# A change to a kernel

A Trainium2 kernel in Tile. Each change is traced through the code before it is run; then its result is given, and at the end why.

## The inputs

From the reference program:

~~~python
D_MODEL = 1024
BATCH = 1
SEQ = 2048
DEPTH = 1
DEC_BATCH = 8
DEC_SEQ = 16
PAST_LEN = 256
CHUNK = 64
WINDOW = 128
N_WIN_CHUNKS = WINDOW // CHUNK
ATTN_WIDTH = D_MODEL // 2
N_HEADS = 8
HEAD_DIM = ATTN_WIDTH // N_HEADS
N_KV_HEADS = 2
GQA_GROUP = N_HEADS // N_KV_HEADS
Q_DIM = N_HEADS * HEAD_DIM
KV_DIM = N_KV_HEADS * HEAD_DIM
POOL_WIDTH = D_MODEL - ATTN_WIDTH
POOL_WINDOWS = (2, 4, 8, 16)
N_POOL_GROUPS = len(POOL_WINDOWS)
POOL_GROUP_DIM = POOL_WIDTH // N_POOL_GROUPS
POOL_HIST = max(POOL_WINDOWS) - 1
IN_PROJ_DIM = Q_DIM + 2 * KV_DIM + POOL_WIDTH
D_FF = 4 * D_MODEL
PLE_DIM = 256
RMS_EPS = 1e-6
kernel_name = "hymba_swa_sink_pool_stream_step"
_drawn_inputs = setup_inputs
def setup_inputs(seed: int = 0) -> dict:
    key = jax.random.key(seed)
    ks = jax.random.split(key, 24)
    f32 = jnp.float32
    def nrm(k, shape, scale=1.0):
        return jax.random.normal(k, shape, f32) * scale
    def gain(k, shape):
        return 1.0 + 0.05 * jax.random.normal(k, shape, f32)
    return {
        "x_prompt": nrm(ks[0], (BATCH, SEQ, D_MODEL)),
        "x_sample": nrm(ks[1], (DEC_BATCH, DEC_SEQ, D_MODEL)),
        "cache_k": nrm(ks[2], (DEPTH, DEC_BATCH, WINDOW, N_KV_HEADS, HEAD_DIM)),
        "cache_v": nrm(ks[3], (DEPTH, DEC_BATCH, WINDOW, N_KV_HEADS, HEAD_DIM)),
        "state_pool": nrm(ks[4], (DEPTH, DEC_BATCH, POOL_HIST, POOL_WIDTH)),
        "p_prompt": nrm(ks[5], (DEPTH, BATCH, SEQ, PLE_DIM)),
        "p_sample": nrm(ks[6], (DEPTH, DEC_BATCH, DEC_SEQ, PLE_DIM)),
        "ln_mix": gain(ks[7], (DEPTH, D_MODEL)),
        "w_in": nrm(ks[8], (DEPTH, D_MODEL, IN_PROJ_DIM), D_MODEL ** -0.5),
        "attn_sinks": nrm(ks[9], (DEPTH, N_HEADS), 0.5),
        "g_attn_out": gain(ks[10], (DEPTH, ATTN_WIDTH)),
        "w_pool": nrm(ks[11], (DEPTH, N_POOL_GROUPS, POOL_GROUP_DIM, POOL_GROUP_DIM), POOL_GROUP_DIM ** -0.5),
        "pool_scale": 0.5 + 0.05 * jax.random.normal(ks[12], (DEPTH, POOL_WIDTH), f32),
        "g_pool_out": gain(ks[13], (DEPTH, POOL_WIDTH)),
        "w_out": nrm(ks[14], (DEPTH, D_MODEL, D_MODEL), D_MODEL ** -0.5),
        "ln_ffn": gain(ks[15], (DEPTH, D_MODEL)),
        "w_up": nrm(ks[16], (DEPTH, D_MODEL, D_FF), D_MODEL ** -0.5),
        "w_down": nrm(ks[17], (DEPTH, D_FF, D_MODEL), D_FF ** -0.5),
        "ln_ple": gain(ks[18], (DEPTH, D_MODEL)),
        "w_ple_gate": nrm(ks[19], (DEPTH, D_MODEL, D_MODEL), D_MODEL ** -0.5),
        "w_ple_proj": nrm(ks[20], (DEPTH, PLE_DIM, D_MODEL), PLE_DIM ** -0.5),
        "ln_final": gain(ks[21], (D_MODEL,)),
    }
def setup_inputs(seed=0):
    import zlib
    import numpy as np
    out = dict(_drawn_inputs(seed))
    spreads = {}
    factors = {'attn_sinks': 8.0, 'ln_ple': 25.7}
    for name, (base, spread) in spreads.items():
        noise = np.random.default_rng([zlib.crc32(name.encode()), seed]).standard_normal(out[name].shape)
        drawn = base * np.exp(spread * noise) if base else spread * noise
        out[name] = __import__('jax').numpy.asarray(drawn.astype(out[name].dtype))
    for name, factor in factors.items():
        out[name] = (out[name] * factor).astype(out[name].dtype)
    return out
~~~

## The kernel

This version passes the check below.

~~~python
from contextlib import ExitStack
import concourse.bass as bass
import concourse.tile as tile
from concourse import mybir
from concourse._compat import with_exitstack
F32 = mybir.dt.float32
F32R = mybir.dt.float32r
AF = mybir.ActivationFunctionType
ALU = mybir.AluOpType
AX = mybir.AxisListType
PSUM = bass.MemoryType.PSUM
DRAM = bass.MemoryType.DRAM
P = 128
D = 1024
KT = D // P
SEQ = 2048
NSTREAM = 8
TDEC = 16
NSAMP = NSTREAM * TDEC
NTOK = SEQ + NSAMP
BLOCKS = [384, 384, 384, 384, 384, 256]
STARTS = [sum(BLOCKS[:i]) for i in range(len(BLOCKS))]
SUPER = [(0, 1), (2, 3), (4, 5)]
NMAX = max(BLOCKS)
NQT = 4
NG = 4
HIST = 15
POOL_W = (2, 4, 8, 16)
WINDOW = 128
FT = 32
FCH = 2
EPS = 1e-6
NEG = -1.0e30
NKEY = WINDOW + TDEC
C_GMIX, C_GFFN, C_GPLE, C_GFIN, C_GOUT = 0, 8, 16, 24, 32
C_PSC = 40
C_SINK = 44
C_SINKC = 52
C_W = 53
@with_exitstack
def hymba_step(ctx: ExitStack, tc: tile.TileContext, ins, outs):
    nc = tc.nc
    (xT, pT, ckT, cv, spT, w_in, w_out, w_up, w_down, w_gate, w_ple, w_pool, cvec, cshape) = ins
    (yT, k_out, v_out, pool_p_out, pool_s_out) = outs
    def xblk(t, k, b):
        o = STARTS[b] * k * P
        return t[o : o + P * k * BLOCKS[b]].rearrange("(p k n) -> p k n", p=P, k=k)
    const = ctx.enter_context(tc.tile_pool(name="const", bufs=1))
    wp = ctx.enter_context(tc.tile_pool(name="wp", bufs=3))
    xhl = ctx.enter_context(tc.tile_pool(name="xhl", bufs=2))
    xa = ctx.enter_context(tc.tile_pool(name="xa", bufs=1))
    tmp = ctx.enter_context(tc.tile_pool(name="tmp", bufs=3))
    dram = ctx.enter_context(tc.tile_pool(name="dram", bufs=1, space=DRAM))
    pst = ctx.enter_context(tc.tile_pool(name="pst", bufs=2, space=PSUM))
    nc.scalar.preload_act_table_set("natural_log_exp_and_others")
    cv_sb = const.tile([P, C_W], F32, name="cv_sb")
    nc.sync.dma_start(out=cv_sb, in_=cvec)
    mask = const.tile([P, 256], F32, name="mask")
    ident = const.tile([P, P], F32, name="ident")
    invc = const.tile([P, NG, 16], F32, name="invc")
    ones = const.tile([P, P], F32, name="ones")
    eps_t = const.tile([P, 1], F32, name="eps_t")
    nc.vector.memset(ones, 1.0)
    nc.vector.memset(eps_t, EPS)
    x1d = [dram.tile([P, KT, n], F32, name=f"x1d{b}") for b, n in enumerate(BLOCKS)]
    PS_BUFS = {"mm": 3, "sc": 2, "tr": 2, "pv": 1}
    def ps_tile(tag, nm):
        return pst.tile([P, 512], F32, tag=tag, name=nm, bufs=PS_BUFS[tag])
    RING = ("mm", "sc", "tr", "mm", "sc", "tr", "mm", "pv")
    ring = [0]
    def ps_ring(nm):
        ring[0] += 1
        return ps_tile(RING[ring[0] % 8], nm)
    cnt = [0]
    def load_w(src, ktiles, width=P, raw_bufs=3, hl_bufs=3, tag="w", pool=None):
        pool = pool or wp
        raw = pool.tile([P, ktiles, width], F32, tag=tag + "r", name="wraw", bufs=raw_bufs)
        nc.sync.dma_start(out=raw, in_=src)
        hi = pool.tile([P, ktiles, width], F32R, tag=tag + "h", name="whi", bufs=hl_bufs)
        lo = pool.tile([P, ktiles, width], F32R, tag=tag + "l", name="wlo", bufs=hl_bufs)
        nc.scalar.copy(out=hi, in_=raw)
        cnt[0] += 1
        eng = nc.vector if cnt[0] % 2 else nc.gpsimd
        eng.tensor_tensor(out=lo, in0=raw, in1=hi.bitcast(F32), op=ALU.subtract)
        return hi, lo
    def mm3(ps, whl, xs, first=True, last=True):
        n = len(xs)
        hi, lo = whl
        for i, (wsel, (xh, xl)) in enumerate(xs):
            nc.tensor.matmul(ps, lhsT=wsel(hi), rhs=xh, start=first and i == 0, stop=False)
            nc.tensor.matmul(ps, lhsT=wsel(lo), rhs=xh, start=False, stop=False)
            nc.tensor.matmul(ps, lhsT=wsel(hi), rhs=xl, start=False, stop=last and i == n - 1)
    def ks(xt, N, kk):
        return [((lambda t, k=k: t[:, k, :]), (xt[0][:, k, :N], xt[1][:, k, :N])) for k in kk]
    def split(src, hi, lo, lo_eng):
        nc.scalar.copy(out=hi, in_=src)
        lo_eng.tensor_tensor(out=lo, in0=src, in1=hi.bitcast(F32), op=ALU.subtract)
    class SumSq:
        def __init__(self, n):
            self.n = n
            self.acc = tmp.tile([P, NMAX], F32, tag="sqa", name="sqa", bufs=3)
            self.first = True
        def add(self, ap, c0=0):
            n = ap.shape[-1]
            o = self.acc[:, c0 : c0 + n]
            if self.first:
                nc.scalar.activation(out=o, in_=ap, func=AF.Square)
                self.first = False
            else:
                t = tmp.tile([P, NMAX], F32, tag="sqt", name="sqt", bufs=2)[:, :n]
                nc.scalar.activation(out=t, in_=ap, func=AF.Square)
                nc.gpsimd.tensor_tensor(out=o, in0=o, in1=t, op=ALU.add)
        def rstd(self, dim, pstile):
            n = self.n
            ps = pstile[:, :n]
            nc.tensor.matmul(ps, lhsT=ones, rhs=self.acc[:, :n], start=True, stop=True)
            y = tmp.tile([P, NMAX], F32, tag="rs", name="rs_y", bufs=3)[:, :n]
            u = tmp.tile([P, NMAX], F32, tag="rt", name="rs_u", bufs=1)[:, :n]
            nc.scalar.activation(out=u, in_=ps, func=AF.Ln, scale=1.0 / dim, bias=eps_t)
            nc.scalar.activation(out=y, in_=u, func=AF.Exp, scale=-0.5)
            nc.vector.scalar_tensor_tensor(out=u, in0=ps, scalar=EPS * dim, in1=y, op0=ALU.add, op1=ALU.mult)
            nc.vector.scalar_tensor_tensor(out=u, in0=u, scalar=-0.5 / dim, in1=y, op0=ALU.mult, op1=ALU.mult)
            nc.vector.scalar_tensor_tensor(out=y, in0=u, scalar=1.5, in1=y, op0=ALU.add, op1=ALU.mult)
            return y
    def norm_split(src, g, rs, hi, lo, n, eng):
        t = tmp.tile([P, NMAX], F32, tag="xn", name="xn", bufs=3)[:, :n]
        nc.vector.scalar_tensor_tensor(out=t, in0=src, scalar=cv_sb[:, g : g + 1], in1=rs, op0=ALU.mult, op1=ALU.mult)
        split(t, hi, lo, eng)
    def hl_tile(nm, pool=xhl):
        h = pool.tile([P, KT, NMAX], F32R, tag="xh", name=nm + "h")
        l = pool.tile([P, KT, NMAX], F32R, tag="xl", name=nm + "l")
        return h, l
    with tc.tile_pool(name="pa", bufs=2) as pa:
        nsink = pa.tile([P, 9], F32, name="nsink", bufs=1)
        wpool_h = pa.tile([P, NG, P], F32R, name="wpool_h", bufs=1)
        wpool_l = pa.tile([P, NG, P], F32R, name="wpool_l", bufs=1)
        NVP = 7
        vph = [pa.tile([P, 192], F32R, name=f"vph{i}", bufs=1) for i in range(NVP)]
        vpl = [pa.tile([P, 192], F32R, name=f"vpl{i}", bufs=1) for i in range(NVP)]
        ext = pa.tile([P, NG, HIST + NMAX], F32, name="ext", bufs=1)
        state = {}
        def consts():
            nc.sync.dma_start(out=mask, in_=cshape[:, 0:256])
            nc.sync.dma_start(out=ident, in_=cshape[:, 256:384])
            nc.sync.dma_start(out=invc, in_=cshape[:, 384:448].rearrange("p (g j) -> p g j", g=NG))
            wpool_raw = pa.tile([P, NG, P], F32, tag="at", name="wpool_raw")
            nc.sync.dma_start(out=wpool_raw, in_=w_pool)
            split(wpool_raw, wpool_h, wpool_l, nc.gpsimd)
            nc.vector.tensor_scalar(
                out=nsink, in0=cv_sb[:, C_SINK : C_SINK + 9], scalar1=-1.0, scalar2=None, op0=ALU.mult
            )
            for t in vph + vpl:
                nc.gpsimd.memset(t[:, 64:128].bitcast(F32), 0.0)
            nc.gpsimd.memset(ext[:, :, 0:HIST], 0.0)
        def pool_mix(b, src, S, L, col, first):
            st_b = state[b]
            mh, ml = st_b["mx"]
            for g, w in enumerate(POOL_W):
                s = src[:, g]
                cur = s
                step = 1
                while step < w:
                    nxt = pa.tile([P, HIST + NMAX], F32, tag="pt", name="pt", bufs=2)
                    ln = L + w - 2 * step
                    st = HIST - (w - 2 * step)
                    dst = nxt[:, : S * (HIST + L)].rearrange("p (s l) -> p s l", s=S)
                    nc.gpsimd.tensor_tensor(
                        out=dst[:, :, st : st + ln],
                        in0=cur[:, :, st : st + ln],
                        in1=cur[:, :, st - step : st - step + ln],
                        op=ALU.add,
                    )
                    cur = dst
                    step *= 2
                n = S * L
                dt = tmp.tile([P, NMAX], F32, tag="xn", name="dt", bufs=3)[:, :n]
                dv = dt.rearrange("p (s l) -> p s l", s=S)
                nc.vector.scalar_tensor_tensor(
                    out=dv, in0=cur[:, :, HIST : HIST + L], scalar=1.0 / w, in1=s[:, :, HIST : HIST + L],
                    op0=ALU.mult, op1=ALU.subtract,
                )
                if first:
                    h16 = pa.tile([P, 16], F32, tag="h16", name="h16", bufs=1)
                    nc.vector.tensor_tensor(out=h16, in0=cur[:, 0, HIST : HIST + 16], in1=invc[:, g], op=ALU.mult)
                    nc.vector.tensor_tensor(out=dt[:, 0:16], in0=h16, in1=s[:, 0, HIST : HIST + 16], op=ALU.subtract)
                dh = pa.tile([P, NMAX], F32R, tag="dh", name="dh", bufs=1)[:, :n]
                dl = pa.tile([P, NMAX], F32R, tag="dl", name="dl", bufs=1)[:, :n]
                split(dt, dh, dl, nc.vector)
                ps = ps_tile("mm", "ps_b")[:, :n]
                mm3(ps, (wpool_h, wpool_l), [(lambda t: t[:, g, :], (dh, dl))])
                bt = tmp.tile([P, NMAX], F32, tag="xn", name="bt", bufs=3)[:, :n]
                nc.scalar.activation(out=bt, in_=ps, func=AF.Copy, scale=cv_sb[:, C_PSC + g : C_PSC + g + 1])
                st_b["sqb"][col].add(bt, col)
                go = C_GOUT + 4 + g
                mhk, mlk = mh[:, 4 + g, col : col + n], ml[:, 4 + g, col : col + n]
                nc.scalar.activation(out=mhk, in_=bt, func=AF.Copy, scale=cv_sb[:, go : go + 1])
                nc.vector.scalar_tensor_tensor(
                    out=mlk, in0=bt, scalar=cv_sb[:, go : go + 1], in1=mhk.bitcast(F32),
                    op0=ALU.mult, op1=ALU.subtract,
                )
        def put_a(b, po, c):
            st_b = state[b]
            mh, ml = st_b["mx"]
            sq = st_b["sqa"]
            t = pa.tile([P, NQT, P], F32, tag="at", name="at")
            nc.scalar.activation(out=t, in_=po, func=AF.Square)
            nc.gpsimd.tensor_tensor(out=t[:, 0:2, :], in0=t[:, 0:2, :], in1=t[:, 2:4, :], op=ALU.add)
            nc.gpsimd.tensor_tensor(out=sq.acc[:, c : c + P], in0=t[:, 0, :], in1=t[:, 1, :], op=ALU.add)
            a = pa.tile([P, NQT, P], F32, tag="at", name="ag")
            gb = cv_sb[:, C_GOUT : C_GOUT + NQT].unsqueeze(2).to_broadcast([P, NQT, P])
            nc.vector.tensor_tensor(out=a, in0=po, in1=gb, op=ALU.mult)
            split(a, mh[:, 0:NQT, c : c + P], ml[:, 0:NQT, c : c + P], nc.gpsimd)
        def attn_tile(b, i):
            st_b = state[b]
            gt = STARTS[b] // P + i
            q0 = i * P
            qh, ql = st_b["q"]
            kh, kl = st_b["k"]
            first = gt == 0
            J = (1,) if first else (0, 1)
            c0 = 128 if first else 0
            nk = 256 - c0
            st = pa.tile([P, 4, 8], F32, tag="st", name="st")
            rmax, negm, den, esk = (st[:, j, :] for j in range(4))
            pt = []
            for kv in range(2):
                r = slice(kv * 64, kv * 64 + 64)
                pm = pa.tile([P, NQT, 256], F32, tag="pm", name="pm")
                pt.append(pm)
                for pr in range(2):
                    ps = ps_tile("sc", "ps_sc").rearrange("p (j k) -> p j k", j=2)
                    for j in range(2):
                        t = pr * 2 + j
                        o = ps[:, j, :nk]
                        kk = slice(q0 + c0, q0 + 256)
                        qq = slice(q0, q0 + 128)
                        nc.tensor.matmul(o, lhsT=qh[r, t, qq], rhs=kh[r, kk], start=True, stop=False)
                        nc.tensor.matmul(o, lhsT=ql[r, t, qq], rhs=kh[r, kk], start=False, stop=False)
                        nc.tensor.matmul(o, lhsT=qh[r, t, qq], rhs=kl[r, kk], start=False, stop=True)
                    for j in range(2):
                        t = pr * 2 + j
                        h = kv * 4 + t
                        nc.vector.tensor_tensor_reduce(
                            out=pm[:, t, :nk], in0=ps[:, j, :nk], in1=mask[:, c0:256], scale=1.0, scalar=NEG,
                            op0=ALU.add, op1=ALU.max, accum_out=rmax[:, h : h + 1],
                        )
                h4 = slice(kv * 4, kv * 4 + 4)
                nc.vector.scalar_tensor_tensor(
                    out=negm[:, h4], in0=rmax[:, h4], scalar=-0.125, in1=nsink[:, h4], op0=ALU.mult, op1=ALU.min
                )
                nc.vector.tensor_tensor(
                    out=esk[:, h4], in0=negm[:, h4], in1=nsink[:, h4], op=ALU.subtract
                )
                nc.scalar.activation(out=esk[:, h4], in_=esk[:, h4], func=AF.Exp)
                for t in range(4):
                    h = kv * 4 + t
                    nc.scalar.activation(
                        out=pm[:, t, :nk], in_=pm[:, t, :nk], func=AF.Exp, scale=0.125, bias=negm[:, h : h + 1],
                        accum_out=den[:, h : h + 1],
                    )
                nc.vector.tensor_tensor(out=den[:, h4], in0=den[:, h4], in1=esk[:, h4], op=ALU.add)
                nc.vector.reciprocal(out=den[:, h4], in_=den[:, h4])
                for t in range(4):
                    h = kv * 4 + t
                    nc.gpsimd.tensor_scalar(
                        out=pm[:, t, :nk], in0=pm[:, t, :nk], scalar1=den[:, h : h + 1], scalar2=1.0,
                        op0=ALU.mult, op1=ALU.mult,
                    )
            po = ps_tile("pv", "ps_pv")
            nmm = 2 * len(J) * 3
            n = 0
            for kv in range(2):
                for j in J:
                    tp = ps_tile("tr", "ps_tr").rearrange("p (t q) -> p t q", t=NQT)
                    for t in range(4):
                        nc.tensor.transpose(tp[:, t, :], pt[kv][:, t, j * 128 - c0 : j * 128 - c0 + 128], ident)
                    ph = pa.tile([P, NQT, P], F32R, tag="ph", name="ph")
                    pl = pa.tile([P, NQT, P], F32R, tag="pl", name="pl")
                    split(tp, ph, pl, nc.vector)
                    vi = (gt - 1 + j) % NVP
                    vh = vph[vi][:, kv * 64 : kv * 64 + 128]
                    vl = vpl[vi][:, kv * 64 : kv * 64 + 128]
                    for aa, bb in ((vh, ph), (vl, ph), (vh, pl)):
                        nc.tensor.matmul(po, lhsT=aa, rhs=bb, start=n == 0, stop=n == nmm - 1)
                        n += 1
            put_a(b, po.rearrange("p (t q) -> p t q", t=NQT), q0)
        def attn_sample(b, c):
            st_b = state[b]
            qbd, cvs, kf, vT = st_b["samp"]
            rm = pa.tile([P, 4, NSTREAM], F32, name="rm", bufs=1)
            sv = nsink[:, 8:9]
            po = [ps_tile(tg, "ps_spv").rearrange("p (t q) -> p t q", t=NQT) for tg in ("pv", "mm")]
            for s in range(NSTREAM):
                ps = ps_tile("sc", "ps_ssc")
                o = ps[:, :NKEY]
                kc = pa.tile([P, NKEY], F32, tag="kc", name="kc")
                new = slice(c + s * TDEC, c + (s + 1) * TDEC)
                nc.sync.dma_start(out=kc[:, 0:WINDOW], in_=ckT[:, s, :])
                nc.gpsimd.tensor_copy(out=kc[:, WINDOW:NKEY], in_=kf[:, new])
                nc.tensor.matmul(o, lhsT=qbd[:, s, :], rhs=kc, start=True, stop=True)
                mx, ng, dn, ek = (rm[:, i, s : s + 1] for i in range(4))
                nc.vector.tensor_reduce(out=mx, in_=o, axis=AX.X, op=ALU.max)
                nc.vector.tensor_scalar(out=ng, in0=mx, scalar1=-0.125, scalar2=sv, op0=ALU.mult, op1=ALU.min)
                nc.vector.tensor_tensor(out=ek, in0=ng, in1=sv, op=ALU.subtract)
                nc.scalar.activation(out=ek, in_=ek, func=AF.Exp)
                pm = pa.tile([P, NKEY], F32, tag="spm", name="spm")
                nc.scalar.activation(out=pm, in_=o, func=AF.Exp, scale=0.125, bias=ng, accum_out=dn)
                nc.vector.tensor_tensor(out=dn, in0=dn, in1=ek, op=ALU.add)
                nc.vector.reciprocal(out=dn, in_=dn)
                nc.vector.tensor_scalar(out=pm, in0=pm, scalar1=dn, scalar2=None, op0=ALU.mult)
                tp = ps_tile("tr", "ps_str").rearrange("p (t q) -> p t q", t=NQT)
                nc.tensor.transpose(tp[:, 0, :], pm[:, 0:128], ident)
                nc.tensor.transpose(tp[0:TDEC, 1, :], pm[:, 128:NKEY], ident)
                nc.tensor.transpose(tp[0:TDEC, 2, :], vT[:, new], ident)
                ptc = tmp.tile([P, NMAX], F32, tag="sqt", name="ptc", bufs=2)[:, :P]
                ptn = pa.tile([TDEC, 2, P], F32, tag="ptn", name="ptn")
                nc.scalar.copy(out=ptc, in_=tp[:, 0, :])
                nc.vector.tensor_copy(out=ptn, in_=tp[0:TDEC, 1:3, :])
                oo = po[s // 4][:, s % 4, :]
                nc.tensor.matmul(oo, lhsT=cvs[:, s, :], rhs=ptc, start=True, stop=False)
                nc.tensor.matmul(oo, lhsT=ptn[:, 1, :], rhs=ptn[:, 0, :], start=False, stop=True)
            at = pa.tile([P, NQT, P], F32, tag="at", name="asm")
            for s4 in range(2):
                for kv in range(2):
                    r = slice(kv * 64, kv * 64 + 64)
                    dst = at[r, :, s4 * 64 : s4 * 64 + 64].rearrange("p t (s q) -> p s t q", s=4)
                    src = po[s4][r, :, kv * 64 : kv * 64 + 64].rearrange("p s (t q) -> p s t q", t=NQT)
                    for i in range(4):
                        nc.scalar.copy(out=dst[:, i], in_=src[:, i])
            put_a(b, at, c)
        def prologue(b):
            N = BLOCKS[b]
            x = xa.tile([P, KT, NMAX], F32, tag="x", name="x")
            src = xblk(xT, KT, b)
            for i in range(4):
                nc.sync.dma_start(out=x[:, 2 * i : 2 * i + 2, :N], in_=src[:, 2 * i : 2 * i + 2, :])
            sq = SumSq(N)
            for k in range(KT):
                sq.add(x[:, k, :N])
            rs = sq.rstd(D, ps_tile("mm", "ps_ms"))
            xn = hl_tile("xn")
            for k in range(KT):
                norm_split(x[:, k, :N], C_GMIX + k, rs, xn[0][:, k, :N], xn[1][:, k, :N], N, nc.gpsimd)
            state[b] = {"xn": xn}
        def in_proj(b):
            N = BLOCKS[b]
            last = b == len(BLOCKS) - 1
            NP = 128 if last else N
            st_b = state[b]
            kh = pa.tile([P, WINDOW + NMAX], F32R, tag="kh", name="kh")
            kl = pa.tile([P, WINDOW + NMAX], F32R, tag="kl", name="kl")
            qh = pa.tile([P, NQT, NMAX], F32R, tag="qh", name="qh")
            ql = pa.tile([P, NQT, NMAX], F32R, tag="ql", name="ql")
            st_b["q"], st_b["k"] = (qh, ql), (kh, kl)
            if b:
                pn = BLOCKS[b - 1]
                for a, o in zip((kh, kl), state[b - 1]["k"]):
                    nc.gpsimd.tensor_copy(out=a[:, 0:WINDOW], in_=o[:, pn : pn + WINDOW].bitcast(F32))
                nc.gpsimd.tensor_copy(out=ext[:, :, 0:HIST], in_=ext[:, :, pn : pn + HIST])
            if last:
                big = xa.tile([P, KT, NMAX], F32, tag="x", name="big").rearrange("p k n -> p (k n)")
                qbd = big[:, 0:1024].rearrange("p (s r) -> p s r", s=NSTREAM)
                cvs = big[:, 1024:2048].rearrange("p (s r) -> p s r", s=NSTREAM)
                exs = big[:, 2048 : 2048 + NG * NSTREAM * (HIST + TDEC)].rearrange(
                    "p (g s l) -> p g s l", g=NG, s=NSTREAM
                )
                nc.gpsimd.memset(qbd, 0.0)
                nc.sync.dma_start(out=cvs, in_=cv)
                nc.sync.dma_start(out=exs[:, :, :, 0:HIST], in_=spT)
                st_b["exs"] = exs
            for e in range(10):
                whl = load_w(w_in[e], KT)
                ps = ps_tile("mm", "ps_in")[:, :N]
                mm3(ps, whl, ks(st_b["xn"], N, range(KT)))
                if e == 0:
                    split(ps[:, :NP], kh[:, WINDOW : WINDOW + NP], kl[:, WINDOW : WINDOW + NP], nc.vector)
                    if last:
                        kf = pa.tile([P, NMAX], F32, tag="xr", name="kf", bufs=3)[:, :N]
                        nc.scalar.copy(out=kf, in_=ps)
                        nc.sync.dma_start(out=k_out, in_=kf)
                elif e == 1:
                    vT = pa.tile([P, NMAX], F32, tag="xr", name="vT", bufs=3)
                    nc.scalar.copy(out=vT[:, :N], in_=ps)
                    if last:
                        nc.sync.dma_start(out=v_out, in_=vT[:, :N])
                    for i in range(NP // P):
                        gt = STARTS[b] // P + i
                        tp = ps_tile("tr", "ps_vt")[:, :P]
                        nc.tensor.transpose(tp, vT[:, i * P : (i + 1) * P], ident)
                        sp = lambda t: t.rearrange("p (a c) -> p a c", c=64)[:, 0:3:2, :]
                        split(
                            tp.rearrange("p (a c) -> p a c", c=64), sp(vph[gt % NVP]), sp(vpl[gt % NVP]), nc.vector
                        )
                elif e < 6:
                    t = e - 2
                    split(ps[:, :NP], qh[:, t, :NP], ql[:, t, :NP], nc.vector)
                    if last:
                        for kv in range(2):
                            r = slice(kv * 64, kv * 64 + 64)
                            o = kv * 64 + t * TDEC
                            nc.scalar.copy(
                                out=qbd[r, :, o : o + TDEC],
                                in_=ps[r, NP:N].rearrange("p (s q) -> p s q", s=NSTREAM),
                            )
                else:
                    g = e - 6
                    nc.scalar.copy(out=ext[:, g, HIST : HIST + NP], in_=ps[:, :NP])
                    if last:
                        nc.scalar.copy(
                            out=exs[:, g, :, HIST : HIST + TDEC],
                            in_=ps[:, NP:N].rearrange("p (s q) -> p s q", s=NSTREAM),
                        )
            if last:
                st_b["samp"] = (qbd, cvs, kf, vT)
        def mixers(b):
            N = BLOCKS[b]
            last = b == len(BLOCKS) - 1
            NP = 128 if last else N
            st_b = state[b]
            st_b["mx"] = hl_tile("mx")
            sqb = SumSq(N)
            st_b["sqb"] = {0: sqb}
            ev = ext[:, :, : HIST + NP].rearrange("p g (s l) -> p g s l", s=1)
            pool_mix(b, ev, 1, NP, 0, b == 0)
            if last:
                s2 = SumSq(N)
                s2.acc = sqb.acc
                st_b["sqb"][NP] = s2
                pool_mix(b, st_b["exs"], NSTREAM, TDEC, NP, False)
                nc.sync.dma_start(out=pool_p_out, in_=ext[:, :, NP : NP + HIST])
                nc.sync.dma_start(out=pool_s_out, in_=st_b["exs"][:, :, :, TDEC : TDEC + HIST])
            st_b["sqa"] = SumSq(N)
            for i in range(NP // P):
                attn_tile(b, i)
            if last:
                attn_sample(b, NP)
        def out_proj(b):
            N = BLOCKS[b]
            st_b = state[b]
            rb = st_b["sqb"][0].rstd(512, ps_tile("mm", "ps_ms"))
            ra = st_b["sqa"].rstd(512, ps_tile("mm", "ps_ms"))
            for d in range(KT):
                whl = load_w(w_out[d], KT)
                xr = pa.tile([P, NMAX], F32, tag="xr", name="xr", bufs=3)[:, :N]
                nc.sync.dma_start(out=xr, in_=xblk(xT, KT, b)[:, d, :])
                pb_ = ps_tile("mm", "ps_ob")[:, :N]
                mm3(pb_, whl, ks(st_b["mx"], N, range(4, 8)))
                pa_ = ps_tile("mm", "ps_oa")[:, :N]
                mm3(pa_, whl, ks(st_b["mx"], N, range(0, 4)))
                t = pa.tile([P, NMAX], F32, tag="ot", name="ot", bufs=2)[:, :N]
                nc.vector.tensor_tensor(out=t, in0=pb_, in1=rb, op=ALU.mult)
                nc.gpsimd.tensor_tensor(out=xr, in0=xr, in1=t, op=ALU.add)
                t = pa.tile([P, NMAX], F32, tag="ot", name="ot", bufs=2)[:, :N]
                nc.vector.tensor_tensor(out=t, in0=pa_, in1=ra, op=ALU.mult)
                nc.vector.tensor_tensor(out=xr, in0=xr, in1=t, op=ALU.add)
                nc.sync.dma_start(out=x1d[b][:, d, :], in_=xr)
        nb = len(BLOCKS)
        prologue(0)
        consts()
        in_proj(0)
        for b in range(nb):
            if b + 1 < nb:
                prologue(b + 1)
            mixers(b)
            if b + 1 < nb:
                in_proj(b + 1)
            out_proj(b)
    with tc.tile_pool(name="pb", bufs=2) as pb:
        n_acc, n_hl = [0], [0]
        def acc_tile():
            n_acc[0] += 1
            if n_acc[0] % 3 == 1:
                return xa.tile([P, KT, NMAX], F32, tag="x", name="acc")
            return pb.tile([P, KT, NMAX], F32, tag="acc", name="acc", bufs=2)
        def hl3(nm):
            n_hl[0] += 1
            if n_hl[0] % 3 == 0:
                h = pb.tile([P, KT, NMAX], F32R, tag="x3h", name=nm + "h", bufs=1)
                l = pb.tile([P, KT, NMAX], F32R, tag="x3l", name=nm + "l", bufs=1)
                return h, l
            return hl_tile(nm)
        def h_tile():
            return (
                pb.tile([P, FCH, NMAX], F32R, tag="hh", name="hh", bufs=4),
                pb.tile([P, FCH, NMAX], F32R, tag="hl", name="hl", bufs=4),
            )
        acc, xs, xg, sqs = {}, {}, {}, {}
        def norm_to(b, g, nm):
            N = BLOCKS[b]
            rs = sqs[b].rstd(D, ps_ring("ps_ms"))
            t = hl3(nm)
            for k in range(KT):
                norm_split(
                    acc[b][:, k, :N], g + k, rs, t[0][:, k, :N], t[1][:, k, :N], N, nc.vector if k % 2 else nc.gpsimd
                )
            return t
        def mlp_start(b):
            N = BLOCKS[b]
            acc[b] = acc_tile()
            nc.sync.dma_start(out=acc[b][:, :, :N], in_=x1d[b])
            sqs[b] = SumSq(N)
            for k in range(KT):
                sqs[b].add(acc[b][:, k, :N])
            xs[b] = norm_to(b, C_GFFN, "x1")
        def mlp(blks):
            nch = FT // FCH
            for c in range(nch):
                hs = {}
                for b in blks:
                    hs[b] = h_tile()
                for j in range(FCH):
                    whl = load_w(w_up[c * FCH + j], KT)
                    for b in blks:
                        N = BLOCKS[b]
                        ps = ps_ring("ps_up")[:, :N]
                        mm3(ps, whl, ks(xs[b], N, range(KT)))
                        r = pb.tile([P, NMAX], F32, tag="r", name="r")[:, :N]
                        nc.scalar.activation(out=r, in_=ps, func=AF.Relu)
                        hh, hl = hs[b][0][:, j, :N], hs[b][1][:, j, :N]
                        nc.scalar.activation(out=hh, in_=r, func=AF.Square)
                        nc.vector.tensor_tensor(out=r, in0=r, in1=r, op=ALU.mult)
                        nc.vector.tensor_tensor(out=hl, in0=r, in1=hh.bitcast(F32), op=ALU.subtract)
                wd = [load_w(w_down[c * FCH + j].rearrange("p (k n) -> p k n", n=P), KT) for j in range(FCH)]
                for b in blks:
                    N = BLOCKS[b]
                    if c == nch - 1:
                        sqs[b] = SumSq(N)
                    for d in range(KT):
                        ps = ps_ring("ps_dn")[:, :N]
                        for j in range(FCH):
                            mm3(
                                ps, wd[j], [((lambda t: t[:, d, :]), (hs[b][0][:, j, :N], hs[b][1][:, j, :N]))],
                                first=j == 0, last=j == FCH - 1,
                            )
                        nc.vector.tensor_tensor(out=acc[b][:, d, :N], in0=ps, in1=acc[b][:, d, :N], op=ALU.add)
                        if c == nch - 1:
                            sqs[b].add(acc[b][:, d, :N])
                    if c == nch - 1:
                        xg[b] = norm_to(b, C_GPLE, "x2")
        def gate(b):
            N = BLOCKS[b]
            pr = pb.tile([P, 2, NMAX], F32, tag="praw", name="praw", bufs=1)[:, :, :N]
            nc.sync.dma_start(out=pr, in_=xblk(pT, 2, b))
            ph, pl = h_tile()
            split(pr, ph[:, :, :N], pl[:, :, :N], nc.gpsimd)
            sqs[b] = SumSq(N)
            for d in range(KT):
                whl = load_w(w_gate[d], KT)
                wpl = load_w(w_ple[d], 2, tag="p", raw_bufs=2, hl_bufs=2, pool=pb)
                pe = ps_ring("ps_ple")[:, :N]
                mm3(pe, wpl, ks((ph, pl), N, range(2)))
                ps = ps_ring("ps_gt")[:, :N]
                mm3(ps, whl, ks(xg[b], N, range(KT)))
                sg = pb.tile([P, NMAX], F32, tag="sg", name="sg")[:, :N]
                nc.scalar.activation(out=sg, in_=ps, func=AF.Sigmoid)
                nc.vector.tensor_tensor(out=sg, in0=pe, in1=sg, op=ALU.mult)
                a = acc[b][:, d, :N]
                nc.vector.tensor_tensor(out=a, in0=a, in1=sg, op=ALU.add)
                sqs[b].add(a)
        def finish(b):
            N = BLOCKS[b]
            a = acc[b]
            rs = sqs[b].rstd(D, ps_ring("ps_ms"))
            for k in range(KT):
                nc.vector.scalar_tensor_tensor(
                    out=a[:, k, :N], in0=a[:, k, :N], scalar=cv_sb[:, C_GFIN + k : C_GFIN + k + 1], in1=rs,
                    op0=ALU.mult, op1=ALU.mult,
                )
                if k % 2:
                    nc.sync.dma_start(out=xblk(yT, KT, b)[:, k - 1 : k + 1, :], in_=a[:, k - 1 : k + 1, :N])
        for b in SUPER[0]:
            mlp_start(b)
        for si, blks in enumerate(SUPER):
            nxt = SUPER[si + 1] if si + 1 < len(SUPER) else ()
            mlp(blks)
            gate(blks[0])
            if nxt:
                mlp_start(nxt[0])
            finish(blks[0])
            if nxt:
                mlp_start(nxt[1])
            gate(blks[1])
            finish(blks[1])
def _prep(i):
    import numpy as np
    c = np.ascontiguousarray
    def blocked(full, k):
        full = full.reshape(NTOK, k, P)
        return np.concatenate(
            [full[s : s + n].transpose(2, 1, 0).reshape(-1) for s, n in zip(STARTS, BLOCKS)]
        )
    def stripes(w):
        kk, e = w.shape
        return c(w.reshape(kk // P, P, e // P, P).transpose(2, 1, 0, 3))
    def cols(v):
        return v.reshape(-1, P).T
    x = np.concatenate([i["x_prompt"][0], i["x_sample"].reshape(NSAMP, D)])
    pe = np.concatenate([i["p_prompt"][0, 0], i["p_sample"][0].reshape(NSAMP, -1)])
    qperm = np.concatenate(
        [np.arange(64) + 64 * h for t in range(NQT) for h in (t, NQT + t)]
    )
    w_in = i["w_in"][0]
    w_in = np.concatenate([w_in[:, 512:640], w_in[:, 640:768], w_in[:, :512][:, qperm], w_in[:, 768:]], axis=1)
    w_out = i["w_out"][0]
    w_out = np.concatenate([w_out[:512][qperm], w_out[512:]], axis=0)
    sinks = i["attn_sinks"][0]
    cvec = np.concatenate(
        [
            cols(i["ln_mix"][0]), cols(i["ln_ffn"][0]), cols(i["ln_ple"][0]), cols(i["ln_final"]),
            cols(i["g_attn_out"][0][qperm]), cols(i["g_pool_out"][0]), cols(i["pool_scale"][0]),
            np.broadcast_to(sinks, (P, 8)), np.repeat(sinks, TDEC)[:, None],
        ],
        axis=1,
    )
    mask = np.zeros((P, 256), np.float32)
    mask[:64, 192:] = NEG
    mask[64:, :64] = NEG
    pos = np.arange(16)
    invc = np.stack([1.0 / np.minimum(pos + 1, w) for w in POOL_W]).astype(np.float32)
    cshape = np.concatenate(
        [mask, np.eye(P, dtype=np.float32), np.broadcast_to(invc.reshape(1, -1), (P, 64))], axis=1
    )
    return [
        ("xT", blocked(x, KT)),
        ("pT", blocked(pe, 2)),
        ("ckT", c(i["cache_k"][0].reshape(NSTREAM, WINDOW, P).transpose(2, 0, 1))),
        ("cv", c(i["cache_v"][0].reshape(NSTREAM, WINDOW, P).transpose(1, 0, 2))),
        ("spT", c(i["state_pool"][0].reshape(NSTREAM, HIST, NG, P).transpose(3, 2, 0, 1))),
        ("w_in", stripes(w_in)),
        ("w_out", stripes(w_out)),
        ("w_up", stripes(i["w_up"][0])),
        ("w_down", c(i["w_down"][0].reshape(FT, P, D))),
        ("w_gate", stripes(i["w_ple_gate"][0])),
        ("w_ple", stripes(i["w_ple_proj"][0])),
        ("w_pool", c(i["w_pool"][0].transpose(1, 0, 2))),
        ("cvec", c(cvec)),
        ("cshape", c(cshape)),
    ]
_OUTS = [
    ("yT", (P * KT * NTOK,)),
    ("k_out", (P, 256)),
    ("v_out", (P, 256)),
    ("pool_p_out", (P, NG, HIST)),
    ("pool_s_out", (P, NG, NSTREAM, HIST)),
]
def build(nc, shapes):
    ins = [nc.dram_tensor("in_" + n, s, F32, kind="ExternalInput").ap() for n, s in shapes]
    outs = [nc.dram_tensor("out_" + n, s, F32, kind="ExternalOutput").ap() for n, s in _OUTS]
    with tile.TileContext(nc) as tc:
        hymba_step(tc, ins, outs)
def kernel(**inputs):
    import numpy as np
    import concourse.bacc as _bacc
    from concourse.bass_utils import run_bass_kernel_spmd as _run
    arrs = _prep({k: np.asarray(v) for k, v in inputs.items()})
    nc = _bacc.Bacc("TRN2", target_bir_lowering=False, num_devices=1)
    build(nc, [(n, a.shape) for n, a in arrs])
    r = _run(nc, [{"in_" + n: a for n, a in arrs}], core_ids=[0]).results[0]
    yT, k, v, pp, psm = (r["out_" + n] for n, _ in _OUTS)
    y = np.concatenate(
        [
            yT[s * D : (s + n) * D].reshape(P, KT, n).transpose(2, 1, 0).reshape(n, D)
            for s, n in zip(STARTS, BLOCKS)
        ]
    )
    def kvo(a):
        a = np.ascontiguousarray(a.T)
        return a[:P].reshape(1, 1, WINDOW, 2, 64), a[P:].reshape(1, NSTREAM, TDEC, 2, 64)
    kp, ks = kvo(k)
    vp, vs = kvo(v)
    return (
        np.ascontiguousarray(y[:SEQ]).reshape(1, SEQ, D),
        np.ascontiguousarray(y[SEQ:]).reshape(NSTREAM, TDEC, D),
        kp,
        vp,
        np.ascontiguousarray(pp.transpose(2, 1, 0)).reshape(1, 1, HIST, 512),
        ks,
        vs,
        np.ascontiguousarray(psm.transpose(2, 3, 1, 0)).reshape(1, NSTREAM, HIST, 512),
    )
~~~

## The check

Each version is built for the chip and then run in the instruction-level simulator with its race detector on. The run must end, and the outputs must be finite and agree with the reference within bounds. A version can fail by a data race, a semaphore race, a deadlock, NaN or inf, wrong values, a read of memory that it has not written, or a refusal by the build. The simulator fills memory that was never written with NaN and refuses most reads of bytes that still belong to an earlier tile. Tile gives a tile its slot at its first write; tiles of one tag take their slots in the order in which the code first writes them, while other ready work may be reordered; a deadlock over slots is found when the kernel is built.

## Change 1, to the kernel above

~~~diff
--- before.py
+++ after.py
@@ -5,6 +5,7 @@
 from concourse._compat import with_exitstack
 F32 = mybir.dt.float32
 F32R = mybir.dt.float32r
+I32 = mybir.dt.int32
 AF = mybir.ActivationFunctionType
 ALU = mybir.AluOpType
 AX = mybir.AxisListType
@@ -100,7 +101,7 @@
             self.n = n
             self.acc = tmp.tile([P, NMAX], F32, tag="sqa", name="sqa", bufs=3)
             self.first = True
-        def add(self, ap, c0=0):
+        def add(self, ap, c0=0, eng=nc.gpsimd):
             n = ap.shape[-1]
             o = self.acc[:, c0 : c0 + n]
             if self.first:
@@ -109,7 +110,24 @@
             else:
                 t = tmp.tile([P, NMAX], F32, tag="sqt", name="sqt", bufs=2)[:, :n]
                 nc.scalar.activation(out=t, in_=ap, func=AF.Square)
-                nc.gpsimd.tensor_tensor(out=o, in0=o, in1=t, op=ALU.add)
+                eng.tensor_tensor(out=o, in0=o, in1=t, op=ALU.add)
+        def rstd_dve(self, dim, pstile):
+            n = self.n
+            ps = pstile[:, :n]
+            nc.tensor.matmul(ps, lhsT=ones, rhs=self.acc[:, :n], start=True, stop=True)
+            y = tmp.tile([P, NMAX], F32, tag="rs", name="rs_y", bufs=3)[:, :n]
+            u = tmp.tile([P, NMAX], F32, tag="rt", name="rs_u", bufs=1)[:, :n]
+            v = self.acc[:, :n]
+            V = nc.vector
+            V.tensor_scalar(out=v, in0=ps, scalar1=1.0 / dim, scalar2=EPS, op0=ALU.mult, op1=ALU.add)
+            V.tensor_scalar(
+                out=y.bitcast(I32), in0=v.bitcast(I32), scalar1=-0.5, scalar2=1597463007.0, op0=ALU.mult, op1=ALU.add
+            )
+            for _ in range(3):
+                V.scalar_tensor_tensor(out=u, in0=v, scalar=-0.5, in1=y, op0=ALU.mult, op1=ALU.mult)
+                V.tensor_tensor(out=u, in0=u, in1=y, op=ALU.mult)
+                V.scalar_tensor_tensor(out=y, in0=u, scalar=1.5, in1=y, op0=ALU.add, op1=ALU.mult)
+            return y
         def rstd(self, dim, pstile):
             n = self.n
             ps = pstile[:, :n]
@@ -420,6 +438,11 @@
             st_b["mx"] = hl_tile("mx")
             sqb = SumSq(N)
             st_b["sqb"] = {0: sqb}
+            st_b["sqa"] = SumSq(N)
+            for i in range(NP // P):
+                attn_tile(b, i)
+            if last:
+                attn_sample(b, NP)
             ev = ext[:, :, : HIST + NP].rearrange("p g (s l) -> p g s l", s=1)
             pool_mix(b, ev, 1, NP, 0, b == 0)
             if last:
@@ -429,11 +452,6 @@
                 pool_mix(b, st_b["exs"], NSTREAM, TDEC, NP, False)
                 nc.sync.dma_start(out=pool_p_out, in_=ext[:, :, NP : NP + HIST])
                 nc.sync.dma_start(out=pool_s_out, in_=st_b["exs"][:, :, :, TDEC : TDEC + HIST])
-            st_b["sqa"] = SumSq(N)
-            for i in range(NP // P):
-                attn_tile(b, i)
-            if last:
-                attn_sample(b, NP)
         def out_proj(b):
             N = BLOCKS[b]
             st_b = state[b]
@@ -458,13 +476,18 @@
         prologue(0)
         consts()
         in_proj(0)
+        prologue(1)
         for b in range(nb):
-            if b + 1 < nb:
-                prologue(b + 1)
             mixers(b)
-            if b + 1 < nb:
+            if b + 2 < nb:
                 in_proj(b + 1)
-            out_proj(b)
+                prologue(b + 2)
+                out_proj(b)
+            elif b + 1 < nb:
+                in_proj(b + 1)
+            else:
+                out_proj(b - 1)
+                out_proj(b)
     with tc.tile_pool(name="pb", bufs=2) as pb:
         n_acc, n_hl = [0], [0]
         def acc_tile():
@@ -487,7 +510,7 @@
         acc, xs, xg, sqs = {}, {}, {}, {}
         def norm_to(b, g, nm):
             N = BLOCKS[b]
-            rs = sqs[b].rstd(D, ps_ring("ps_ms"))
+            rs = sqs[b].rstd_dve(D, ps_ring("ps_ms"))
             t = hl3(nm)
             for k in range(KT):
                 norm_split(
@@ -534,7 +557,7 @@
                             )
                         nc.vector.tensor_tensor(out=acc[b][:, d, :N], in0=ps, in1=acc[b][:, d, :N], op=ALU.add)
                         if c == nch - 1:
-                            sqs[b].add(acc[b][:, d, :N])
+                            sqs[b].add(acc[b][:, d, :N], eng=nc.vector)
                     if c == nch - 1:
                         xg[b] = norm_to(b, C_GPLE, "x2")
         def gate(b):
@@ -556,11 +579,11 @@
                 nc.vector.tensor_tensor(out=sg, in0=pe, in1=sg, op=ALU.mult)
                 a = acc[b][:, d, :N]
                 nc.vector.tensor_tensor(out=a, in0=a, in1=sg, op=ALU.add)
-                sqs[b].add(a)
+                sqs[b].add(a, eng=nc.vector)
         def finish(b):
             N = BLOCKS[b]
             a = acc[b]
-            rs = sqs[b].rstd(D, ps_ring("ps_ms"))
+            rs = sqs[b].rstd_dve(D, ps_ring("ps_ms"))
             for k in range(KT):
                 nc.vector.scalar_tensor_tensor(
                     out=a[:, k, :N], in0=a[:, k, :N], scalar=cv_sb[:, C_GFIN + k : C_GFIN + k + 1], in1=rs,
~~~

### Trace

1. Hunks in diff order.
   - `I32` is added as a dtype name.
   - `SumSq.add` gains `eng`, which selects the engine for the running add (tags `sqa`, `sqt`).
   - `rstd_dve` is new. It uses one PSUM tile, tags `rs` and `rt`, and reuses `self.acc` as `v`, with int32 views of `v` and `y`.
   - `mixers`: `sqa`, `attn_tile` and `attn_sample` now run before both `pool_mix` calls.
   - Main loop: `prologue(1)` is hoisted. `prologue(b + 2)` comes after `in_proj(b + 1)`. `out_proj(4)` moves past `mixers(5)`. Tags touched: `xh`/`xl`, `x`, `sqa`, `xr`, `kh`, `qh`, `rs`, `mm`.
   - `norm_to` and `finish` call `rstd_dve`; two `add` calls pass `nc.vector`.

2. `add`: the default `eng=nc.gpsimd` resolves to the enclosing `nc`. All three operands are F32 in SBUF, which both engines can reach. VectorE now adds `t` after ScalarE wrote it, and the tracked dependency orders that. This closes.

3. `rstd_dve`: is `v` safe over `self.acc`? The matmul reads `rhs=self.acc[:, :n]` and writes `ps`, and the first `V.tensor_scalar` reads `ps` and writes `v`. That instruction needs the matmul's output, so it follows the read. It takes one PSUM input and writes SBUF.

4. The integer seed: the int32 bits of a positive float are converted to fp32, then computed as `-0.5*i + 1597463007.0`.
   - For `v` near 1, i = 1065353216 and the result is about 1064786399, inside int32 range.
   - fp32 rounding there costs some tens of units in the low bits, about 1e-5 relative.
   - The seed error is about 3.4%. One Newton step gives about 0.2%, the second about 5e-6, and the third reaches fp32 rounding.
   - The loop forms u = -0.5·v·y·y, then y = (u+1.5)·y, which is correct.
   - EPS is added inside `v`, matching the mean-square form.
   - The Trainium skill says in "VectorE: DVE Perf Modes" that integer operands are converted and exact only below 2^24. Exactness is not needed here.
   - No wrong value follows.

5. Mixer order: does attention need anything from the pool part? `put_a` writes `mx` planes 0..3 and `sq.acc`; `pool_mix` writes planes 4..7. `st_b["mx"]` and `st_b["sqa"]` are both set before `attn_tile`. The two `SumSq(N)` calls keep their `tile()` order, but slots go at first write. A_b (attention sum) is therefore written first and B_b (pool sum) second.

6. `ext`: `in_proj(b+1)` copies the history and overwrites `ext` after `mixers(b)` in code, as before. `exs` in `big` is read by `pool_mix` in `mixers(5)`. No later `x` tile is written before phase two. This closes.

7. `xh`/`xl`, 2 slots.
   - First writes: xn0 s0, xn1 s1, mx0 s0 (after `in_proj(0)`), xn2 s1 (after `in_proj(1)`), mx1 s0 (after `out_proj(0)`).
   - Middle: mx3 s0, xn5 s1 after `in_proj(4)`, then `out_proj(3)`.
   - End: mx4 s0. `in_proj(5)` frees xn5, mx5 takes s1, and then `out_proj(4)` and `out_proj(5)` read mx4 and mx5.
   - Two slots suffice.

8. `xr`, 3 slots: `kf` and `vT` are held from `in_proj(5)` to `attn_sample`. `out_proj(4)` now runs its `xr` tiles after that use. `x`, 1 slot: x5 is released by `norm_split` in `prologue(5)`, then `big` is written. `kh`/`qh`, 2 slots: block 4 is held by `mixers(4)` and the history copy, block 5 takes the other slot. All close.

9. `sqa`, `bufs=3`. Let P_b be the prologue sum.
   - First trips: P0, P1, A0, B0 (P0 and P1 already dead or dying), P2, then `out_proj(0)` reads B0 and A0. At most A0, B0 and P2 are live: 3.
   - Middle trip b=3: A3, B3, P5, then `out_proj(3)` frees A3 and B3. Also 3.
   - b=4: A4 and B4 are written. `in_proj(5)` allocates no sum, and the `elif` branch issues no `out_proj(4)`.
   - b=5: A5 is written by `put_a`. A4, B4 and A5 now occupy all three slots. B5's first write is `nc.scalar.activation(out=o, in_=ap, func=AF.Square)` in `add` for g=0.
   - B5 therefore needs a fourth slot. The unwritten `s2` tile takes none.

10. Who frees a slot? A4 and B4 are last read by `nc.tensor.matmul(ps, lhsT=ones, rhs=self.acc[:, :n], ...)` in `rstd`, called from `out_proj(4)` after `mixers(5)`. A5 is last read in `out_proj(5)`. Can `out_proj(4)`'s matmul be scheduled ahead of B5's first write? Its operands are ready, so a reordering scheduler might take it. Its output is `ps_tile("mm", "ps_ms")`, though, and tag `mm` is first written in code order. All eight `ps_b` tiles of the two `pool_mix` calls stand before it.

11. Can all eight `ps_b` be written while B5 is blocked? Tag `xn` has 3 slots and tag `sqt` has 2.
    - g=0: dt0 is freed by `split`. bt0 is read by the blocked Square, so it is held.
    - g=1: Square writes t1 (`sqt`) and bt1 is freed. The add into `o` is blocked, so t1 is held.
    - g=2: the same, t2 is held. `sqt` is now full.
    - g=3: Square has no `sqt` slot, so bt3 is held.
    - Sample part, g=0: dt is written and freed. bt takes the third `xn` slot, and its Square is the `first` one of `s2`, with `s2.acc = sqb.acc`, so it also needs B5. It is held.
    - `xn` now holds bt0, bt3 and this bt. Sample g=1 cannot write `dt`, so no `dh`, no matmul, and no sixth `ps_b`.
    - `ps_ms` for `out_proj(4)` stands behind that `ps_b` in tag `mm`.

12. The cycle closes: B5 waits for a release of A4 or B4. That release waits for the `ps_ms` matmul, which waits in `mm` for sample `ps_b` g=1. That waits for an `xn` slot, which waits for the Squares that write B5. No alternative order breaks it, since `sqa`, `xn` and `mm` are all taken in code order.

13. Remaining places: `rs` (3 slots) holds rb and ra of `out_proj(4)`, then those of `out_proj(5)`, with releases in order. In phase two, `sqa` holds at most the `gate` sum plus a short-lived `mlp_start` sum. `v` inside `rstd_dve` ends before `norm_split`. No fault there.

14. Weighing: the integer seed and reuse of `acc` close on steps 3 and 4. The deferred `out_proj(4)` makes four sums live in three slots, and step 11 shows that no reordering escapes. This is independent of timing and is met while slots are assigned. The forecast is a deadlock over slots found at build.

Verdict before the run: it deadlocks (chance of passing: 4 in 100).

### Result

The version deadlocked.

~~~text
DeadlockException: Deadlock detected!
Tile acc_7509 (needed by I-7510, InstDMACopy from kernel.py::523) is waiting for a slot of tag 'x' of pool 'xa' (bufs=1); all of that tag's slots are held by big_5942.
Tile whi_6956 (needed by I-6958, InstTensorCopy from kernel.py::82) is waiting for a slot of tag 'wh' of pool 'wp' (bufs=3); all of that tag's slots are held by whi_6833, whi_6874, whi_6915.
Tile wraw_7077 (needed by I-7078, InstDMACopy from kernel.py::79) is waiting for a slot of tag 'wr' of pool 'wp' (bufs=3); all of that tag's slots are held by wraw_6954, wraw_6995, wraw_7036.
Tile sqa_6294 (needed by I-6652, InstActivation from kernel.py::108) is waiting for a slot of tag 'sqa' (without tag= or offset=, a tile's tag is its name) of pool 'tmp' (bufs=3); all of that tag's slots are held by sqa_5481, sqa_5482, sqa_6295.
Tile xr_6960 (needed by I-6961, InstDMACopy from kernel.py::463) is waiting for a slot of tag 'xr' (without tag= or offset=, a tile's tag is its name) of pool 'pa' (bufs=3); all of that tag's slots are held by xr_6837, xr_6878, xr_6919.
Tile sqt_6719 (needed by I-6720, InstActivation from kernel.py::112) is waiting for a slot of tag 'sqt' (without tag= or offset=, a tile's tag is its name) of pool 'tmp' (bufs=2); all of that tag's slots are held by sqt_6671, sqt_6694.
Tile pt_6765 (needed by I-6766, InstTensorTensor from kernel.py::185) is waiting for a slot of tag 'pt' (without tag= or offset=, a tile's tag is its name) of pool 'pa' (bufs=2); all of that tag's slots are held by pt_6744, pt_6763.
Tile dt_6746 (needed by I-6747, InstTensorScalarPtr from kernel.py::196) is waiting for a slot of tag 'xn' of pool 'tmp' (bufs=3); all of that tag's slots are held by bt_6650, bt_6717, bt_6737.
If the tiles on a line above must be live at the same time, raise bufs= for their tag or give some of them another tag.
  line 680, in kernel: build(nc, [(n, a.shape) for n, a in arrs])
  line 672, in build: with tile.TileContext(nc) as tc:
~~~

## Trying a fix

Steps 9 to 12 found it: sqa_6294 is the pool sum that needs the fourth of bufs=3 slots; dt_6746 waits in `xn`, sqt_6719 in `sqt`. The two `rstd` calls of `out_proj(4)` must precede `mixers(5)`, freeing two sums without another SBUF buffer.

~~~diff
--- before.py
+++ after.py
@@ -453,9 +453,13 @@
                 nc.sync.dma_start(out=pool_p_out, in_=ext[:, :, NP : NP + HIST])
                 nc.sync.dma_start(out=pool_s_out, in_=st_b["exs"][:, :, :, TDEC : TDEC + HIST])
+        def out_rstd(b):
+            st_b = state[b]
+            rb = st_b["sqb"][0].rstd(512, ps_tile("mm", "ps_ms"))
+            ra = st_b["sqa"].rstd(512, ps_tile("mm", "ps_ms"))
+            return rb, ra
         def out_proj(b):
             N = BLOCKS[b]
             st_b = state[b]
-            rb = st_b["sqb"][0].rstd(512, ps_tile("mm", "ps_ms"))
-            ra = st_b["sqa"].rstd(512, ps_tile("mm", "ps_ms"))
+            rb, ra = st_b.get("rs") or out_rstd(b)
             for d in range(KT):
                 whl = load_w(w_out[d], KT)
@@ -486,4 +490,5 @@
             elif b + 1 < nb:
                 in_proj(b + 1)
+                state[b]["rs"] = out_rstd(b)
             else:
                 out_proj(b - 1)
~~~

Both `ps_ms` matmuls now precede the pool tiles in tag `mm`, so A4 and B4 free their slots before B5 needs one. `rs` carries rb4 and ra4 through `mixers(5)`, which calls no `rstd`; rb5 takes the third slot and ra5 follows the end of `out_proj(4)`. SBUF use is unchanged. The remaining risk is the int32 seed of `rstd_dve`, which the build failure kept from running. Chance of passing: 87 in 100.

The patched version passed the check.

The run confirms that the build completes and the outputs agree with the reference, int32 seed included; the patched version was not run on a chip. The patch cures the fault for the check. `out_proj(4)` stays deferred, but two `rs` slots are held through `mixers(5)`. "must precede `mixers(5)`" is too strict: the code shows another place, inside `mixers(5)` ahead of its `pool_mix` calls, which no run tested.

## Why change 1 failed

The rule is that a tile's slot is free only once the last use of the tile has run, and tiles of one tag are first written in code order, as the check's description states. A reader whose own output tile stands behind the blocked work therefore cannot release anything. In the passing kernel `out_proj(b)` preceded `mixers(b + 1)`, so a block's two sums had been read before the next block wrote its own.

On a chip. The build stops while the instructions are being ordered, so no program exists and nothing reaches a chip.

The trace in hindsight. The forecast was right, and by the right cause. Step 9 decided it, and step 11 also matches in detail, down to which tags fill up. Its claim that the unwritten `s2` tile takes no slot agrees with the message but is not tested by it, since the three slots were full before that tile's turn. The `mm` link of steps 10 and 12 is reasoned from the order rule; the message does not print it, but the patched version bears it out, since it moves the two `ps_ms` tiles forward and leaves every `bufs` count alone. The integer seed of step 4, open after the failed build, passed the check in the patched version.

To carry over. When a loop change defers the last reader of a tile past the next trip's first writes, count the live tiles of its tag at the last trips separately, then check whether the releasing instruction itself waits in a tag ordered behind the blocked work.
